# A change to a kernel

A Trainium2 kernel in raw Bass. Each change is traced through the code before it is run; then its result is given, and at the end why.

## The inputs

From the reference program:

~~~python
D_MODEL = 1024
BATCH = 1
SEQ = 256
DEPTH = 2
N_A_LAYERS = DEPTH // 2
N_B_LAYERS = DEPTH - N_A_LAYERS
D_FF = ((8 * D_MODEL // 3) + 127) // 128 * 128
CONV_WIDTH = 31
HEAD_DIM = 128
N_HEADS = D_MODEL // HEAD_DIM
MOBA_BLOCK = 256
MOBA_TOPK = 3
Q_CHUNK = 32
RMS_EPS = 1e-6
LN_EPS = 1e-5
MACARON_WEIGHT = 0.5
NEG_INF = -1e30
GRID_W = 64
NORM_EPS = 1e-6
NA_HEADS = 8
NA_HEAD_DIM = 64
NA_WIDTH = NA_HEADS * NA_HEAD_DIM
NA_KH_MAX = 8
NA_KW = 16
SSD_D_INNER = D_MODEL
SSD_HEAD_DIM = 64
SSD_HEADS = SSD_D_INNER // SSD_HEAD_DIM
SSD_GROUPS = 4
SSD_STATE = 128
SSD_CONV = 4
SSD_CHUNK = 128
SSD_CONV_DIM = SSD_D_INNER + 2 * SSD_GROUPS * SSD_STATE
DT_MIN = 0.001
DT_MAX = 0.1
EVEN_SPLITS = [NA_WIDTH, 2 * NA_WIDTH, 3 * NA_WIDTH,
               3 * NA_WIDTH + SSD_D_INNER,
               3 * NA_WIDTH + SSD_D_INNER + SSD_CONV_DIM]
EVEN_IN_WIDTH = 3 * NA_WIDTH + SSD_D_INNER + SSD_CONV_DIM + 2 * SSD_HEADS
EVEN_MIX_WIDTH = NA_WIDTH + SSD_D_INNER
def setup_inputs(seed=0):
    out = dict(first_inputs(seed))
    for name, value in second_inputs(seed + 1).items():
        if name != "x":
            out[name + "_2"] = value
    return out
def setup_inputs(seed=0):
    import zlib
    import numpy as np
    out = dict(_drawn_inputs(seed))
    spreads = {}
    factors = {'ffn_norm_post': 3.133,
     'kv_norm': 3.862,
     'even_mix_norm_2': 4.556,
     'na_q_norm_2': 8.0,
     'na_k_norm_2': 8.0,
     'na_rel_bias_2': 8.0,
     'ssd_conv_b_2': 8.0,
     'ssd_D_2': 200.0,
     'ssd_out_norm_2': 6.736,
     'odd_mix_norm_2': 8.0,
     'gqa_q_norm_2': 8.0,
     'gqa_k_norm_2': 8.0,
     'ffn_norm_2': 5.234}
    for name, (base, spread) in spreads.items():
        noise = np.random.default_rng([zlib.crc32(name.encode()), seed]).standard_normal(out[name].shape)
        drawn = base * np.exp(spread * noise) if base else spread * noise
        out[name] = __import__('jax').numpy.asarray(drawn.astype(out[name].dtype))
    for name, factor in factors.items():
        out[name] = (out[name] * factor).astype(out[name].dtype)
    return out
~~~

## The kernel

This version passes the check below. Parts that the changes do not touch are left out, as marked.

~~~python
from contextlib import ExitStack
import numpy as np
import concourse.bass as bass
from concourse import mybir
F32 = mybir.dt.float32
F32R = mybir.dt.float32r
ACT = mybir.ActivationFunctionType
ALU = mybir.AluOpType
AX = mybir.AxisListType
D = 1024
FF = 2816
NJ = FF // 256
RAW = 7
RING = 5
TAPS = 31
NGAIN = 3
BIG = 1.0e33
NEG = -1.0e30
GAINS = (["pre00", "post00", "mixpre0", "lng", "lnb", "mixpost0", "pre01", "post01", "pre10", "post10",
          "kv", "mixpre1", "mixpost1", "pre11", "post11", "evenmix", "ssdnorm", "ffn0", "oddmix", "ffn1"])
CST = {}
COLS = {}
def _layout(table, items):
    at = 0
    for name, n in items:
        table[name] = (at, n)
        at += n
    return at
N_CST = _layout(CST, [("ident", 128), ("tf", 128), ("tb", 128), ("ones", 128), ("mf", 128), ("mb", 128),
                      ("dm", 512), ("sel", 18), ("win", 128), ("cos", 128), ("sin", 128)])
N_KEEP = 128
N_COLS = _layout(COLS, [("dw", 8 * TAPS), ("dwb", 8), ("cw", 64), ("cb", 16), ("wdt", 256)])
def constants():
    c = np.zeros((128, N_CST), np.float32)
    def put(name, v):
        a, n = CST[name]
        c[:, a:a + n] = v.reshape(128, n)
    i = np.arange(128)
    put("ident", np.eye(128))
    put("tf", (i[:, None] <= i[None, :]))
    put("tb", (i[:, None] >= i[None, :]))
    put("ones", np.ones((128, 128)))
    put("mf", np.where(i[:, None] <= i[None, :], 0.0, NEG))
    put("mb", np.where(i[:, None] >= i[None, :], 0.0, NEG))
    q = i[:, None, None] + 128 * np.arange(2)[None, :, None]
    k = np.arange(256)[None, None, :]
    head = np.arange(16)
    put("sel", np.concatenate([i[:, None] % 16 == head, i[:, None] // 16 % 2 == 0, i[:, None] // 16 % 2 == 1], axis=1))
    put("dm", np.where(k <= q, q - k, BIG))
    cq = i % 64
    st = np.clip(cq - 8, 0, 48)
    kc = np.arange(64)
    inside = (kc[None] >= st[:, None]) & (kc[None] < st[:, None] + 16)
    put("win", np.stack([inside, np.where(inside, 0.0, NEG)], axis=1))
    t = i[:, None] + 128 * np.arange(2)[None, :]
    freqs = (np.float32(10000.0) ** (-np.arange(0, 32, 2, dtype=np.float32) / np.float32(32))).astype(np.float32)
    ang = np.concatenate([(t // 64).astype(np.float32)[:, :, None] * freqs,
                          (t % 64).astype(np.float32)[:, :, None] * freqs], axis=-1)
    put("cos", np.repeat(np.cos(ang), 2, axis=-1))
    s = np.repeat(np.sin(ang), 2, axis=-1)
    s[:, :, 0::2] *= -1.0
    put("sin", s)
    return c
def pack_stream(i):
    out = []
    def cols(w, spans):
        w = np.concatenate([w[:, a:b] for a, b in spans], axis=1)
        v = w.reshape(2, 4, 128, 512).transpose(0, 2, 1, 3).reshape(2, 128, 2048)
        out.extend([v[0], v[1]])
    def rows(w, r0):
        out.append(w[r0:r0 + 256].reshape(2, 128, 1024).transpose(1, 0, 2).reshape(128, 2048))
    def ffn(wgu, wd):
        for j in range(NJ):
            cols(wgu, [(256 * j, 256 * j + 256), (FF + 256 * j, FF + 256 * j + 256)])
            if j:
                rows(wd, 256 * (j - 1))
        rows(wd, 256 * (NJ - 1))
# ... lines 78 to 98 left out
    for j in (2, 0, 1):
        cols(i["odd_w_qkv_2"][0], [(512 * j, 512 * j + 512)])
    for j in range(4):
        rows(i["odd_w_out_2"][0], 256 * j)
    ffn(i["ffn_w13_2"][1], i["ffn_w2_2"][1])
    return np.stack(out)
def pack_rows(i):
    a, b = i["ffn_norm_pre"], i["ffn_norm_post"]
    v = {"pre00": a[0, 0], "post00": b[0, 0], "pre01": a[0, 1], "post01": b[0, 1],
         "pre10": a[1, 0], "post10": b[1, 0], "pre11": a[1, 1], "post11": b[1, 1],
         "mixpre0": i["mix_norm_pre"][0], "mixpre1": i["mix_norm_pre"][1],
         "mixpost0": i["mix_norm_post"][0], "mixpost1": i["mix_norm_post"][1],
         "lng": i["conv_ln_g"][0], "lnb": i["conv_ln_b"][0], "kv": i["kv_norm"],
         "evenmix": i["even_mix_norm_2"][0], "ssdnorm": i["ssd_out_norm_2"][0],
         "ffn0": i["ffn_norm_2"][0], "ffn1": i["ffn_norm_2"][1], "oddmix": i["odd_mix_norm_2"][0]}
    return np.stack([v[n] for n in GAINS])
SMALL = {}
N_SMALL = _layout(SMALL, [("naq", 64), ("nak", 64), ("gq", 64), ("gk", 64), ("dtb", 32), ("alog", 32), ("dskip", 16)])
def pack_small(i):
    return np.concatenate([i["na_q_norm_2"][0], i["na_k_norm_2"][0], i["gqa_q_norm_2"][0], i["gqa_k_norm_2"][0],
                           i["ssd_dt_bias_2"][0].ravel(), i["ssd_A_log_2"][0].ravel(), i["ssd_D_2"][0]])[None]
def pack_cols(i):
    def tiles(v, n):
        return v.reshape(-1, n, 128).transpose(2, 1, 0).reshape(128, -1)
    wdt = i["even_w_in_2"][0][:, 4608:4640].reshape(8, 128, 32).transpose(1, 0, 2).reshape(128, 256)
    return np.concatenate([tiles(i["conv_w_dw"][0], 8), tiles(i["conv_b_dw"], 8), tiles(i["ssd_conv_w_2"][0], 16),
                           tiles(i["ssd_conv_b_2"], 16), wdt], axis=1)
def pack_bias(i):
    return np.concatenate([i["conv_b_in"][0].reshape(2, 4, 256).transpose(1, 0, 2).ravel(), i["conv_b_out"][0]])[None]
def build(nc, x_in, w_in, rows_in, small_in, cols_in, bias_in, rpb_in, cst_in, out, stop=None):
    ctx = ExitStack()
    with ctx:
        def sb(name, shape, dt=F32, stack=ctx):
            return stack.enter_context(nc.sbuf_tensor(name, shape, dt))
        sems = {}
        counts = {}
        def sem(key):
            sems[key] = ctx.enter_context(nc.semaphore("s_" + key))
            counts[key] = 0
            return key
# ... lines 139 to 141 left out
        passed = {e: {} for e in engines}
        def wait(e, *toks):
            for tok in toks:
                if tok is None:
                    continue
                key, n = tok
                if passed[e].get(key, 0) < n:
                    engines[e].wait_ge(sems[key], n)
                    passed[e][key] = n
        def signal(key, ins, n=1):
            counts[key] += n
            ins.then_inc(sems[key], n)
            return (key, counts[key])
        def A(after, out_, in_, func, **kw):
            wait("act", *after)
            return signal("act", nc.scalar.activation(out_, in_, func, **kw))
        def V(after, op, *a, **kw):
            wait("dve", *after)
            return signal("dve", op(*a, **kw))
        def G(after, op, *a, **kw):
            wait("pool", *after)
            return signal("pool", op(*a, **kw))
        TT, TS, STT = nc.vector.tensor_tensor, nc.vector.tensor_scalar, nc.vector.scalar_tensor_tensor
        def load(e, key, dst, src, after=()):
            wait(e, *after)
            return signal(key, engines[e].dma_start(dst, src), 16)
        def MM(o, l, r, start, stop, skip=False):
            return nc.tensor.matmul(o, l, r, start=start, stop=stop, skip_group_check=skip)
        def mm3(o, lh, ll, rh, rl, start, stop):
            MM(o, lh, rh, start, False)
            MM(o, lh, rl, False, False)
            return MM(o, ll, rh, False, stop)
        def done(ins):
            return signal("pe", ins)
        def spread(ap, at, n):
            dims = [list(d) for d in ap.ap]
            return bass.AP(tensor=ap.tensor, offset=ap.offset, ap=dims[:at] + [[0, n]] + dims[at:])
        ps = ctx.enter_context(nc.psum_tensor("ps", [128, 4096], F32))
        emptied = {b: [] for b in range(8)}
        def bank(b, n=1):
            return ps[:, 512 * b:512 * (b + n)]
        def after_emptied(*bs):
            for b in bs:
                wait("pe", *emptied[b])
                emptied[b] = []
        with ExitStack() as same:
# ... lines 188 to 191 left out
        xTh = sb("xTh", [128, 8, 2, 128], F32R)
        xTl = sb("xTl", [128, 8, 2, 128], F32R)
        gains = sb("gains", [128, NGAIN, D])
        xn = sb("xn", [128, 2, D])
        tmp = sb("tmp", [128, D])
        ident = sb("ident", [128, 128])
        cols = sb("cols", [128, N_COLS])
        small = sb("small", [128, N_SMALL])
        st = sb("st", [128, 512])
        mhalf = sb("mhalf", [128, 8])
# ... lines 202 to 204 left out
        for n in range(NGAIN):
            sem(f"gain{n}")
        for n in ("x0", "x1", "ident", "cols", "small", "bias", "cst", "out", "nab0", "nab1"):
            sem(n)
        at = [0]
        def stat(n=1):
            a = at[0]
            at[0] += n
            assert at[0] <= 512
            return st[:, a:a + n]
        t_half = G([], nc.gpsimd.memset, mhalf[:, :], -0.5)
        t_one = G([], nc.gpsimd.memset, ones1[:, :], 1.0)
        x_v = x_in.rearrange("(t p) d -> p t d", p=128)
        t_x = [load("act", f"x{t}", x[:, t, :], x_v[:, t, :]) for t in range(2)]
        t_ident = load("act", "ident", ident[:, :], cst_in[:, 0:128])
        t_cols = load("act", "cols", cols[:, :], cols_in)
        n_pieces = w_in.shape[0]
        fetched, landed, split_done, multiplied = [0], {}, {}, {}
        def fetch():
            while fetched[0] < n_pieces and (fetched[0] < RAW or fetched[0] - RAW in multiplied):
                p = fetched[0]
                after = [multiplied[p - RAW]] if p >= RAW else []
                landed[p] = load("sp", f"raw{p % RAW}", raw[:, p % RAW, :], w_in[p], after)
                fetched[0] += 1
        n_split = [0]
        hi_done = {}
        def split_hi():
            p = n_split[0]
            fetch()
            after = [multiplied[p - RING]] if p >= RING else []
            hi_done[p] = A([landed[p], *after], wh[:, p % RING, :], raw[:, p % RAW, :], ACT.Copy)
        def split_lo():
            p = n_split[0]
            split_done[p] = V([hi_done[p]], TT, wl[:, p % RAW, :], raw[:, p % RAW, :], wh[:, p % RING, :].bitcast(F32), ALU.subtract)
            n_split[0] += 1
        def split():
            split_hi()
            split_lo()
        def room():
            fetch()
            return n_split[0] in landed and (n_split[0] < RING or n_split[0] - RING in multiplied)
        def top_up(n=RING):
            while n and room():
                split()
                n -= 1
        t_small = load("sp", "small", small[:, :], spread(small_in[0, :], 0, 128))
        g_at, g_tok, gain_applied = [0], {}, {}
        def gain_to(n):
            while g_at[0] < min(n, len(GAINS)):
                i = g_at[0]
                after = gain_applied[i - NGAIN] if i >= NGAIN else []
                g_tok[i] = load("sp", f"gain{i % NGAIN}", gains[:, i % NGAIN, :], spread(rows_in[i, :], 0, 128), after)
                g_at[0] += 1
        def gain(name):
            i = GAINS.index(name)
            return gains[:, i % NGAIN, :], g_tok[i], i
        def gain_next():
            while g_at[0] < len(GAINS) and g_at[0] - NGAIN in gain_applied:
                gain_to(g_at[0] + 1)
# ... lines 264 to 267 left out
        def take(n):
            p = piece[0]
            piece[0] += n
            while n_split[0] < p + n:
                split()
            return p
        def parts(p, k):
            return (wh[:, p % RING, :].rearrange("p (k n) -> p k n", k=k),
                    wl[:, p % RAW, :].rearrange("p (k n) -> p k n", k=k))
        def wcols(p):
            return parts(p, 4)
        def wrows(p):
            return parts(p, 2)
        def project(p, t, b, act, act_tok, bias=None, mid=None):
            wait("pe", *act_tok[t])
            after_emptied(b)
            if bias is not None:
                MM(bank(b), ones1[0:1, :], bias, True, False)
            for half in range(2):
                wait("pe", split_done[p + half])
                H, L = wcols(p + half)
                for k in range(4):
# ... lines 290 to 295 left out
                if half == 0 and mid:
                    mid()
                    wait("pe", *act_tok[t])
            return tok
        def project_t(p, act, act_tok, b0):
            wait("pe", *act_tok[0], *act_tok[1], split_done[p], split_done[p + 1])
            toks = []
            for n in range(4):
# ... lines 304 to 307 left out
                for kk in range(8):
                    H, L = wcols(p + kk // 4)
# ... lines 310 to 317 left out
        def down(p, t, lhs, first, last_, toks=()):
            wait("pe", split_done[p], *toks)
            if first:
                after_emptied(2 * t, 2 * t + 1)
            H, L = wrows(p)
# ... lines 323 to 332 left out
        xn_turned = [[], []]
        tmp_added = [[]]
        def rstd(tok, ss, mul, add, n=1):
            v, r = stat(n), stat(n)
            g = G([tok], nc.gpsimd.tensor_scalar, v, ss, mul, add, ALU.mult, ALU.add)
            return G([g, t_half], nc.gpsimd.tensor_tensor, r, v, mhalf[:, 0:n], ALU.pow), r
# ... lines 339 to 354 left out
        def transposed(src, n, b, after):
            wait("pe", t_ident, *after)
            after_emptied(b)
            for k in range(n):
                m = nc.tensor.transpose(bank(b)[:, 128 * k:128 * k + 128], src(k), ident[:, :])
            return done(m)
        def hilo(b, src, dh, dl, tok, after=()):
            h = A([tok, *after], dh, src, ACT.Copy)
            v = V([h], TT, dl, src, dh.bitcast(F32), ALU.subtract)
            emptied[b] = [v]
            return v
        def flip(t, src, tok, act, after=()):
            toks = []
            for b in range(2):
                tr = transposed(lambda k: src[:, 512 * b + 128 * k:512 * b + 128 * k + 128], 4, 6 + b, [tok])
                s = bank(6 + b).rearrange("p (k n) -> p k n", k=4)
                toks.append(hilo(6 + b, s, act[0][:, 4 * b:4 * b + 4, t, :], act[1][:, 4 * b:4 * b + 4, t, :], tr, after))
            return tr, toks
        def norm_stat(t):
            ss = stat()
            s = A([x_tok[t], *xn_turned[t]], xn[:, t, :], x[:, t, :], ACT.Square, accum_out=ss)
            return rstd(s, ss, 1.0 / D, 1e-6)
        xn_ready = [None, None]
        x_stats = [None, None]
        def pre_scale(t, name, stats=None):
            g, rs = stats or norm_stat(t)
            x_stats[t] = (g, rs)
            ga, gt, gi = gain(name)
            xn_ready[t] = V([g, gt, x_tok[t]] + xn_turned[t], STT, xn[:, t, :], x[:, t, :], rs, ga, ALU.mult, ALU.mult)
            gain_applied[gi] = [xn_ready[t]]
        def pre_turn(t, act, after=()):
            tr, toks = flip(t, xn[:, t, :], xn_ready[t], act, after)
            xn_turned[t] = [tr]
            return toks
        xT = (xTh, xTl)
        ready = [None, None]
        xT_multiplied = [[]]
        def ffn(tag, ph_w, post_name, half, pre_name):
            ph = ExitStack()
            with ph:
# ... lines 395 to 399 left out
                def act_of(j, t, b, tok):
                    a = bank(b)
                    s = A([tok, *hb_turned.get((j - 2, t), ()), *ph_w], sg[:, j % 2, t, :], a[:, 0:256], ACT.Silu)
                    h_tok[j, t] = V([s], TT, hb[:, j % 2, t, :], sg[:, j % 2, t, :], a[:, 256:512], ALU.mult)
                    emptied[b] = [h_tok[j, t]]
                def turn(j, ts):
                    b = 6 + (j + ts[0]) % 2
                    after_emptied(b)
                    wait("pe", t_ident, *[h_tok[j, t] for t in ts])
                    for ft in range(2):
                        for t in ts:
# ... lines 411 to 420 left out
                def dn(j, p, t):
                    tok = down(p, t, lambda k: (hTh[:, j % 2, k, t, :], hTl[:, j % 2, k, t, :]), j == 0,
                               j == NJ - 1, [hT_tok[j, t]])
                    if t == 1:
                        hT_multiplied[j] = [tok]
                    return tok
# ... lines 427 to 443 left out
                def close(t):
                    tok = project(p, t, 4 + t, xT, ready)
                    act_of(j, t, 4 + t, tok)
                    if t == 1:
                        xT_multiplied[0] = [tok]
                    dn(j - 1, p + 2, t)
                    turn(j, [t])
                    top_up(1)
                    return dn(j, p + 3, t)
                seam(close, post_name, half, pre_name)
        def seam(close, post_name, half, pre_name):
            for t in range(2):
                tok = close(t)
                if t == 1 and pre_name:
                    ready[0] = pre_turn(0, xT, xT_multiplied[0])
                    top_up(1)
                post(t, tok, post_name, half)
                if t == 1:
                    top_up(1)
                if pre_name:
                    pre_scale(t, pre_name)
            gain_next()
        def turn1():
            ready[1] = pre_turn(1, xT, xT_multiplied[0])
        def pair(act, act_ready, between, taken, later=None, bias=None, fresh=2):
            p = take(2)
            for t in range(2):
                for j in range(2):
                    if t == 0 and j == 1:
                        take(2)
                    b = 4 * (1 - t) + j
                    tok = project(p + 2 * j, t, b, act, act_ready, bias(j) if bias else None,
                                  (between, later)[t] if j else None)
                    taken(j, t, b, tok)
                    top_up(fresh)
        def write_out():
            for t in range(2):
                tk = load("sp", "out", out.rearrange("(t p) d -> p t d", p=128)[:, t, :], x[:, t, :], [x_tok[t]])
            wait("sp", tk)
            for key in counts:
                if counts[key]:
                    wait("sp", (key, counts[key]))
        def bounds():
            return list(ready[0])
        for t in range(2):
            pre_scale(t, "pre00")
            top_up(1)
        ready[0] = pre_turn(0, xT)
        ph0 = ExitStack()
        ctx.enter_context(ph0)
        brow = sb("brow", [1, 3072], F32, ph0)
        t_b = load("act", "bias", brow[:, :], bias_in)
        ffn("a", [], "post00", True, "mixpre0")
        if stop == "ffn0":
            return write_out()
        ph = ExitStack()
        with ph:
            PADL = TAPS - 1
            W = PADL + 256
            uT = sb("uT", [128, 8, W], F32, ph)
            ca = sb("ca", [128, 8, 256], F32, ph)
            sg = sb("csg", [128, 2, 2, 256], F32, ph)
            ub = sb("cub", [128, 2, 2, 256], F32, ph)
            ya = sb("ya", [128, 2, D], F32, ph)
            e0 = bounds()
            t_z = G(e0, nc.gpsimd.memset, uT[:, :, 0:PADL], 0.0)
            wait("pe", t_b, t_one)
            ub_turned = {}
            dw0, dwb = COLS["dw"][0], COLS["dwb"][0]
            ca_tok = {}
            diag = sb("cdg", [128, 8, 128], F32, ph)
            odd = sb("cod", [128, 256], F32, ph)
            prod = sb("cpr", [128, 2, 256], F32, ph)
            odd_added, diag_multiplied = [[]], {}
            taps, u_turned, n_diag = [], {}, [0]
            def tap_column(c, k):
                return cols[:, dw0 + TAPS * c + k:dw0 + TAPS * c + k + 1]
            def vector_tap(c, k, sums):
                if k == TAPS:
                    ca_tok[c] = V([sums[0], sums[1]], TT, ca[:, c, :], ca[:, c, :], odd[:, :], ALU.add)
                    odd_added[0] = [ca_tok[c]]
                    return
                src, dst = uT[:, c, k:k + 256], (ca[:, c, :], odd[:, :])[k % 2]
                first = [t_z, t_cols, *e0, u_turned[c // 2]]
                if k == 0:
                    v = V(first, TS, dst, src, tap_column(c, k), cols[:, dwb + c:dwb + c + 1], ALU.mult, ALU.add)
                elif k == 1:
                    v = V([*first, *odd_added[0]], TS, dst, src, tap_column(c, k), None, ALU.mult)
                else:
                    v = V([sums[k % 2]], STT, dst, src, tap_column(c, k), dst, ALU.mult, ALU.add)
                sums[k % 2] = v
            def tap_some(n):
                for args in taps[:n]:
                    vector_tap(*args)
                del taps[:n]
            def conv_pool(c):
                first, added = [t_z, t_cols, *e0, u_turned[c // 2]], {}
                for k in range(TAPS):
                    src = uT[:, c, k:k + 256]
                    if k == 0:
                        g = G(first, nc.gpsimd.tensor_scalar, ca[:, c, :], src, tap_column(c, k),
                              cols[:, dwb + c:dwb + c + 1], ALU.mult, ALU.add)
                    else:
                        m = G([*first, *added.get(k - 2, ())], nc.gpsimd.tensor_scalar, prod[:, k % 2, :], src,
                              tap_column(c, k), None, ALU.mult)
                        g = G([m, g], nc.gpsimd.tensor_tensor, ca[:, c, :], ca[:, c, :], prod[:, k % 2, :], ALU.add)
                        added[k] = [g]
                ca_tok[c] = g
            def conv_diagonal(c):
                b = 2 + c // 2 % 2
                after_emptied(b)
                wait("pe", t_z, u_turned[c // 2])
                for k in range(TAPS):
                    n = n_diag[0]
                    n_diag[0] += 1
                    d = A([t_ident, t_cols, *e0, *diag_multiplied.get(n - 8, ())], diag[:, n % 8, :], ident[:, :],
                          ACT.Copy, scale=tap_column(c, k))
                    wait("pe", d)
                    tok = done(MM(bank(b)[:, 0:256], diag[:, n % 8, :], uT[:, c, k:k + 256], k == 0, k == TAPS - 1))
                    diag_multiplied[n] = [tok]
                ca_tok[c] = A([tok], ca[:, c, :], bank(b)[:, 0:256], ACT.Identity, bias=cols[:, dwb + c:dwb + c + 1])
                emptied[b] = [ca_tok[c]]
            def conv_part(j, e):
                u_turned[j] = e
                sums = [None, None]
                taps.extend((2 * j, k, sums) for k in range(TAPS + 1))
                if j == 0:
                    conv_pool(1)
                else:
                    conv_diagonal(2 * j + 1)
            u_tok = {}
            def glu(j, t, b, tok):
                a = bank(b)
                s = A([tok, *ub_turned.get((j - 2, t), ()), *e0], sg[:, j % 2, t, :], a[:, 256:512], ACT.Sigmoid)
                u_tok[j, t] = V([s], TT, ub[:, j % 2, t, :], sg[:, j % 2, t, :], a[:, 0:256], ALU.mult)
                emptied[b] = [u_tok[j, t]]
            def conv_in(j):
                b = 6 + j % 2
                after_emptied(b)
                wait("pe", u_tok[j, 0], u_tok[j, 1])
                for c in range(2):
                    for t in range(2):
                        m = nc.tensor.transpose(bank(b)[:, 256 * c + 128 * t:256 * c + 128 * t + 128],
                                                ub[:, j % 2, t, 128 * c:128 * c + 128], ident[:, :])
                tr = done(m)
                ub_turned[j, 0] = ub_turned[j, 1] = [tr]
                e = A([tr, *e0], uT[:, 2 * j:2 * j + 2, PADL:W], bank(b).rearrange("p (c n) -> p c n", c=2), ACT.Copy)
                emptied[b] = [e]
                return e
            pair(xT, ready, turn1, glu, lambda: conv_part(0, conv_in(0)), lambda j: brow[:, 512 * j:512 * j + 512])
            tap_some(8)
            p = take(4)
            for j in (2, 3):
                for t in range(2):
                    tok = project(p + 2 * j - 4, t, 4 + t, xT, ready, brow[:, 512 * j:512 * j + 512],
                                  None if t else lambda: conv_part(j - 1, conv_in(j - 1)))
                    glu(j, t, 4 + t, tok)
                    tap_some(14)
                    top_up(1)
            conv_part(3, conv_in(3))
            tap_some(len(taps))
            xT_multiplied[0] = [tok]
            lg, lgt, lgi = gain("lng")
            lb, lbt, lbi = gain("lnb")
            centred = []
            for t in range(2):
                after_emptied(2 * t, 2 * t + 1)
                for c in range(8):
                    wait("pe", ca_tok[c])
                    m = nc.tensor.transpose(bank(2 * t, 2)[:, 128 * c:128 * c + 128], ca[:, c, 128 * t:128 * t + 128],
                                            ident[:, :])
                tr = done(m)
                bs, mv, nm = stat(12), stat(2), stat()
                for h in range(2):
                    b = V([tr], nc.vector.bn_stats, bs[:, 6 * h:6 * h + 6], bank(2 * t + h))
                b = V([b], nc.vector.bn_aggr, mv, bs)
                g, r = rstd(b, mv[:, 1:2], 1.0, 1e-5)
                centred.append((g, r, mv, nm))
            for t in range(2):
                g, r, mv, nm = centred[t]
                n = V([g], STT, nm, mv[:, 0:1], -1.0, r, ALU.mult, ALU.mult)
                a = A([n, *e0], ya[:, t, :], bank(2 * t, 2), ACT.Identity, bias=nm, scale=r)
                emptied[2 * t] = emptied[2 * t + 1] = [a]
                centred[t] = a
            for t in range(2):
                v = V([centred[t], lgt], TT, ya[:, t, :], ya[:, t, :], lg, ALU.mult)
                v = V([v, lbt], TT, ya[:, t, :], ya[:, t, :], lb, ALU.add)
                gain_applied[lgi] = gain_applied[lbi] = [v]
                a = A([v, *xn_turned[t]], xn[:, t, :], ya[:, t, :], ACT.Silu)
                tr, ready[t] = flip(t, xn[:, t, :], a, xT, xT_multiplied[0])
                xn_turned[t] = [tr]
            gain_next()
            p = take(4)
            def close(t):
                wait("pe", *ready[t])
                after_emptied(2 * t, 2 * t + 1)
                for h in range(2):
                    MM(bank(2 * t + h), ones1[0:1, :], brow[:, 2048 + 512 * h:2560 + 512 * h], True, False)
                for q in range(4):
                    wait("pe", split_done[p + q])
                    H, L = wrows(p + q)
                    for k in range(2):
                        kk = 2 * q + k
                        for h in range(2):
                            m = mm3(bank(2 * t + h), xTh[:, kk, t, :], xTl[:, kk, t, :], H[:, k, 512 * h:512 * h + 512],
                                    L[:, k, 512 * h:512 * h + 512], False, kk == 7)
                    tok = done(m)
                    if t == 1:
                        multiplied[p + q] = tok
                        if q in (1, 2):
                            top_up(1)
                if t == 1:
                    xT_multiplied[0] = [tok]
                return tok
# ... lines 658 to 665 left out
        def attention(tag, ph, n_pairs, M, W, q_of, k_of, v_of, v_tok, bias, oT, e0, beside):
            sc = sb(f"sc{tag}", [128, 3, 2, 2, 256], F32, ph)
            PT = sb(f"PT{tag}", [128, 2, 2, 2, 256], F32, ph)
# ... lines 669 to 671 left out
            def scores(i):
                u, s = i % 3, 2 * (i % 2)
                after_emptied(s, s + 1)
                for t in range(2):
                    for hh in range(2):
                        l, lt = q_of(2 * i + hh, t)
                        r, rt = k_of(2 * i + hh, W[t])
                        wait("pe", *lt, *rt)
                        m = MM(bank(s + hh)[:, 256 * t:256 * t + W[t]], l, r, True, True)
                tok = done(m)
                after = [tok, *p_turned.get(i - 3, ()), *e0]
                bufs_of, biased, peak, tops = {}, {}, {}, []
                for t in range(2):
                    P = sc[:, u, t, :, 0:W[t]]
                    S = bank(s, 2).rearrange("p (h t n) -> p h t n", h=2, t=2)[:, :, t, 0:W[t]]
# ... lines 687 to 698 left out
            def scaled(parts_of):
                toks = []
                for P, _, _, sm, rc, a in parts_of:
                    r = V([a], nc.vector.reciprocal, rc, sm)
                    for hh in range(2):
                        v = V([r], TS, P[:, hh, :], P[:, hh, :], rc[:, hh:hh + 1], None, ALU.mult)
                    toks.append(v)
                return toks
            def turned(i, toks):
                s, u = i % 2, i % 3
                pt = []
                for kk in range(2):
                    ts = [t for t in range(2) if W[t] > 128 * kk]
                    after_emptied(4 + kk)
                    wait("pe", *toks)
                    for hh in range(2):
                        for t in ts:
# ... lines 716 to 727 left out
            def values(i, pt):
                s, ob = i % 2, 6 + i % 2
                after_emptied(ob)
                wait("pe", *v_tok)
                for hh in range(2):
                    o = bank(ob)[:, 256 * hh:256 * hh + 256] if M == 128 else bank(ob)[64 * hh:64 * hh + 64, 0:256]
                    for kk in range(2):
                        e, lo = pt[kk]
                        wait("pe", e)
                        m = MM(o[:, lo:256], v_of(2 * i + hh, kk), PT[:, s, kk, hh, lo:256], kk == 0, kk == 1)
                tok = done(m)
# ... lines 739 to 746 left out
            def stat2(t, s):
                a = 12 * s + 6 * t
                return bufs[:, a:a + 2], bufs[:, a + 2:a + 4], bufs[:, a + 4:a + 6]
# ... lines 750 to 767 left out
        def close_with(p, o_tok, first_act=None):
            def close(t):
                for q in range(4):
                    tok = down(p + q, t, lambda k: (xTh[:, 2 * q + k, t, :], xTl[:, 2 * q + k, t, :]),
                               q == 0 and first_act is None, q == 3, o_tok[t])
                    if t == 1 and q in (1, 2):
                        top_up(1)
                if t == 1:
                    xT_multiplied[0] = [tok]
                return tok
            return close
        ph = ExitStack()
        with ph:
# ... lines 781 to 790 left out
            def keep_v(j, t, b, tok):
                v_tok.append(A([tok, *e0], vv[:, t, 512 * j:512 * j + 512], bank(b), ACT.Copy))
                emptied[b] = [v_tok[-1]]
            qready = [None, None]
            def q_scale():
                turn1()
                for t in range(2):
                    pre_scale(t, "mixpre1", x_stats[t])
            def q_turned(t):
                qready[t] = pre_turn(t, (qh, ql), e0)
            pair(xT, ready, q_scale, keep_v, lambda: q_turned(0))
            gain_next()
            def heads_t(toks, j, dst, act, tok, scale, b0):
                p = take(2)
                for n, m in enumerate(project_t(p, act, tok, b0)):
                    h = 4 * j + 2 * n
                    e = A([m, *e0], dst[:, h:h + 2, :], bank(b0 + n).rearrange("p (h n) -> p h n", h=2), ACT.Copy, scale=scale)
                    emptied[b0 + n] = [e]
                    toks[h] = toks[h + 1] = e
# ... lines 810 to 815 left out
            def heads_q(j, b0):
                heads_t(q_tok, j, qT, (qh, ql), qready, float(128 ** -0.5), b0)
                top_up(2)
            heads_q(0, 4)
            def alibi(i, t, P, S, after):
                n = P.shape[2]
                for hh in range(2):
                    v = V([t_dm, *after], STT, P[:, hh, :], dm[:, t, 0:n], -float(2.0 ** -(2 * i + hh + 1)), S[:, hh, :],
                          ALU.mult, ALU.add)
                return v
# ... lines 826 to 833 left out
        if stop == "ffn11":
            return write_out()
        def head_norm(src, n, gname, dst, tok, after, mul, add):
            ss, v, r = stat(n), stat(n), stat(n)
            src3 = src.rearrange("p (h d) -> p h d", d=64)
# ... lines 839 to 849 left out
        with ph:
# ... lines 851 to 859 left out
            with ph2:
# ... lines 861 to 875 left out
                def qk_norm(j, t, b, tok):
                    mul, add = (1.0 / 64, 1e-6) if j else (1.0, 64e-6)
                    name = "nak" if j else "naq"
                    v1, v2 = head_norm(bank(b), 8, name, qn[:, j, t, :].rearrange("p (h d) -> p h d", d=64),
                                          tok, e0, mul, add)
                    emptied[b] = [v1]
                    qk_normed[j, t] = v2
                def qk_turn(j, t):
                    dst = kTn if j else qTn
                    b = 6 + (j + t) % 2
                    tr = transposed(lambda k: qn[:, j, t, 128 * k:128 * k + 128], 4, b, [qk_normed[j, t]])
                    e = A([tr, *e0], dst[:, :, 128 * t:128 * t + 128], bank(b).rearrange("p (k n) -> p k n", k=4), ACT.Copy)
                    emptied[b] = [e]
                    qk_tok[j, t] = e
# ... lines 890 to 892 left out
                def nab_load(i):
                    for r in range(4):
                        for j in range(4):
                            off = 2 * i * 465 + (j - r + 7) * 31 - 48
                            src = bass.AP(tensor=rpb_in.tensor, offset=off, ap=[[1, 64], [465, 2], [1, 64]])
                            dst = nabr[64 * (r % 2):64 * (r % 2) + 64, r // 2, :, 64 * j:64 * j + 64]
                            nab_in[i] = load("sp", f"nab{i % 2}", dst, src, [*e0, *nab_read.get(i - 1, ())])
                def nab_mask(i):
                    s, tok = i % 2, nab_in[i]
                    for t in range(2):
                        B = nabr[:, t, :, :]
                        rev = bass.AP(tensor=B.tensor, offset=B.offset + 63, ap=[list(B.ap[0]), [64, 8], [-1, 64]])
                        N8 = nab[:, s, t, :, :].rearrange("p h (j c) -> p (h j) c", c=64)
                        g = G([tok, t_win, *xn_turned[s]], nc.gpsimd.tensor_tensor, N8, rev, spread(win[:, 0, :], 1, 8), ALU.mult)
                        nab_win[i, t] = G([g], nc.gpsimd.tensor_tensor, N8, N8, spread(win[:, 1, :], 1, 8), ALU.add)
                    nab_read[i] = [g]
# ... lines 909 to 912 left out
                after_emptied(6)
                wait("pe", t_cols)
                for t in range(2):
                    for k in range(8):
# ... lines 917 to 965 left out
                def gate(n):
                    j, t, b = n // 2, n % 2, 6 + n % 2
                    if t == 0:
                        zp[0] = take(2)
                    gt = project(zp[0], t, b, xT, ready)
                    z = A([gt, *e0], zs[:, t, 512 * j:512 * j + 512], bank(b), ACT.Copy)
                    emptied[b] = [z]
                    z_in[t].append(z)
                    xT_multiplied[0] = [gt]
# ... lines 975 to 988 left out
                def gate_silu():
                    for t in range(2):
                        z_tok[t].append(A(z_in[t], zs[:, t, :], zs[:, t, :], ACT.Silu))
                def nabias(i, t, P, S, after):
                    v = V([*after, nab_win[i, t]], TT, P, nab[:, i % 2, t, :, :], S, ALU.add)
                    nab_added[i] = [v]
                    xn_turned[i % 2] = [v]
                    if t == 1 and i < 2:
                        nab_mask(i + 2)
                        if i == 0:
                            nab_load(3)
                    return v
# ... lines 1001 to 1018 left out
            TF, TB, ON, MF, MB = (tri[:, i, :] for i in range(5))
# ... lines 1020 to 1028 left out
            t_a2 = V([v_a, *e1], nc.vector.tensor_copy, a2.rearrange("p (m u h) -> p m u h", u=2, h=16),
                     spread(d[1].rearrange("p (m h) -> p m h", h=16), 2, 2))
            wait("pe", t_tri, t_a2)
            for r in range(2):
                T = (TF, TB)[r]
# ... lines 1034 to 1053 left out
            for s in range(2):
                after_emptied(4, 5)
                wait("pe", *[xc_tok[c] for c in range(8, 16)])
                for g in range(4):
                    m = MM(bank(4 + g // 2)[:, 256 * (g % 2):256 * (g % 2) + 256], xc[:, 8 + g, 128 * s:128 * s + 128],
# ... lines 1059 to 1074 left out
            def blocks(l):
                return [(0, 0), (1, 0), (1, 1)] if l == 0 else [(0, 0), (0, 1), (1, 1)]
            def decays(u):
                l, q = u // 4, u % 4
                for i, (r, s) in enumerate(blocks(l)):
                    bk, M, g = (3 * u + i) % 4, Mx[3 * (u % 2) + i], 64 * r + 32 * l
                    after_emptied(bk)
                    wait("pe", t_trir, t_rows)
                    if s == l:
                        MM(bank(bk), trir[:, 0, :], spread(trir[:, 1 + r, :], 1, 4), True, False)
# ... lines 1085 to 1092 left out
            def outputs(u):
                l, q = u // 4, u % 4
                b = 4 + 2 * l + q // 2
                if q % 2 == 0:
                    after_emptied(b)
                wait("pe", *[m_tok[u, i] for i in range(3)], *xd_tok.values())
                for h in range(4):
                    for i, (r, s) in enumerate(blocks(l)):
# ... lines 1101 to 1147 left out
        with ph:
# ... lines 1149 to 1157 left out
            cs = sb("cs", [128, 2, 2, 64], F32, ph)
# ... lines 1159 to 1162 left out
            for m, name in enumerate(("gq", "gk")):
# ... lines 1164 to 1167 left out
                t_gcs = V([], TT, gcs[:, m, 1, :, :].rearrange("p t (m u) -> p t m u", u=2),
                          cs[:, 1, :, :].rearrange("p t (m u) -> p t m u", u=2), turned64, ALU.mult)
            def rope(m, src, n, t, dst, tok):
                a, b = r1[:, 0:64 * n].rearrange("p (h d) -> p h d", d=64), r2[:, 0:64 * n].rearrange("p (h d) -> p h d", d=64)
                sw = bass.AP(tensor=src.tensor, offset=src.offset + 1, ap=[list(src.ap[0]), [64, n], [2, 32], [-1, 2]])
                v2 = G([tok, t_gcs, *rf[0], *e0], nc.gpsimd.tensor_tensor, b.rearrange("p h (m u) -> p h m u", u=2), sw,
                       spread(gcs[:, m, 1, t, :].rearrange("p (m u) -> p m u", u=2), 1, n), ALU.mult)
                v1 = V([tok, t_gcs, *rf[0], *e0], TT, a, src, spread(gcs[:, m, 0, t, :], 1, n), ALU.mult)
                for dd in dst:
                    v = V([v1, v2], TT, dd, a, b, ALU.add)
                rf[0] = [v]
                return v
            qg_tok, qg_rope = {}, {}
            def q_norm(j, t, b, tok):
                dst = qg[:, t, 512 * j:512 * j + 512].rearrange("p (h d) -> p h d", d=64)
                v1, _ = head_norm(bank(b), 8, None, dst, tok, e0, 1.0, 64e-6)
                emptied[b] = [v1]
                qg_rope[j, t] = rope(0, dst, 8, t, [dst], v1)
            def q_turn(j, t):
                b = 6 + t
                tr = transposed(lambda k: qg[:, t, 512 * j + 128 * k:512 * j + 128 * k + 128], 4, b, [qg_rope[j, t]])
                e = A([tr, *e0], qTg[:, 4 * j:4 * j + 4, 128 * t:128 * t + 128], bank(b).rearrange("p (k n) -> p k n", k=4), ACT.Copy)
                emptied[b] = [e]
                qg_tok[j, t] = e
            kg_tok, v_tok, kg_rope = [], [], {}
            def kv_norm(t, b, tok):
                dst = kg[:, t, :].rearrange("p (h d) -> p h d", d=64)
                v1, _ = head_norm(bank(b)[:, 0:256], 4, None, dst, tok, e0, 1.0 / 64, 1e-6)
                a = A([v1, *e0], vg[:, t, :], bank(b)[:, 256:512], ACT.Copy)
                v_tok.append(a)
                emptied[b] = [a]
                kg_rope[t] = rope(1, dst, 4, t, [kd[:, t, :, 0, :], kd[:, t, :, 1, :]], v1)
            def kv_turn(t):
                tr = transposed(lambda k: kd[:, t, k, :, :].rearrange("p a d -> p (a d)"), 4, 6 + t, [kg_rope[t]])
                e = A([tr, *e0], kTg[:, :, 128 * t:128 * t + 128], bank(6 + t).rearrange("p (k n) -> p k n", k=4), ACT.Copy)
                emptied[6 + t] = [e]
                kg_tok.append(e)
            pair(xT, ready, turn1, lambda j, t, b, tok: q_norm(0, t, b, tok) if j else kv_norm(t, b, tok), fresh=0)
            p1 = take(2)
            def q_second(t, b, mid=None):
                tok = project(p1, t, b, xT, ready, None, mid)
                q_norm(1, t, b, tok)
                xT_multiplied[0] = [tok]
# ... lines 1211 to 1224 left out
def kernel(**inputs):
# ... lines 1226 to 1239 left out
    args = [nc.dram_tensor(k, a.shape, mybir.dt.from_np(a.dtype), kind="ExternalInput").ap() for k, a in arrays.items()]
    out = nc.dram_tensor("out_x", (256, D), F32, kind="ExternalOutput").ap()
# ... lines 1242 to 1245 left out
~~~

## The check

Each version is built for the chip and then run in the instruction-level simulator with its race detector on. The run must end, and the outputs must be finite and agree with the reference within bounds. A version can fail by a data race, a semaphore race, a deadlock, NaN or inf, wrong values, a read of memory that it has not written, or a refusal by the build. The simulator fills memory that was never written with NaN and refuses most reads of bytes that still belong to an earlier tile. The race detector takes semaphore waits and drains, with what follows from them, as order. Queue order serves between TensorE's matmuls and transposes, except in the row-tile case below; on another engine it does not order a compute instruction's write after an earlier compute instruction's read, whatever the distance. It also counts as data races, when nothing orders them, two engines on one PSUM bank and 32-partition quadrant, reads included; two matmuls from different row tiles of one tiling mode into one bank and quadrant; and two Pool instructions in which different Q7 cores both read or both write the same 16 partitions, the cores being counted from each operand's start partition. A wait on an engine's compute instruction covers its earlier compute instructions. Most reads of SBUF or PSUM bytes last written under another tensor's name are refused, padding included.

## Change 1, to the kernel above

~~~diff
--- before.py
+++ after.py
@@ -16,7 +16,7 @@
 NGAIN = 3
 BIG = 1.0e33
 NEG = -1.0e30
-GAINS = (["pre00", "post00", "mixpre0", "lng", "lnb", "mixpost0", "pre01", "post01", "pre10", "post10",
+GAINS = (["pre00", "post00", "mixpre0", "mixpost0", "pre01", "post01", "pre10", "post10",
           "kv", "mixpre1", "mixpost1", "pre11", "post11", "evenmix", "ssdnorm", "ffn0", "oddmix", "ffn1"])
 CST = {}
 COLS = {}
@@ -29,7 +29,7 @@
 N_CST = _layout(CST, [("ident", 128), ("tf", 128), ("tb", 128), ("ones", 128), ("mf", 128), ("mb", 128),
                       ("dm", 512), ("sel", 18), ("win", 128), ("cos", 128), ("sin", 128)])
 N_KEEP = 128
-N_COLS = _layout(COLS, [("dw", 8 * TAPS), ("dwb", 8), ("cw", 64), ("cb", 16), ("wdt", 256)])
+N_COLS = _layout(COLS, [("dw", 8 * TAPS), ("dwb", 8), ("cw", 64), ("cb", 16), ("wdt", 256), ("lng", 8), ("lnb", 8)])
 def constants():
     c = np.zeros((128, N_CST), np.float32)
     def put(name, v):
@@ -108,7 +108,7 @@
          "pre10": a[1, 0], "post10": b[1, 0], "pre11": a[1, 1], "post11": b[1, 1],
          "mixpre0": i["mix_norm_pre"][0], "mixpre1": i["mix_norm_pre"][1],
          "mixpost0": i["mix_norm_post"][0], "mixpost1": i["mix_norm_post"][1],
-         "lng": i["conv_ln_g"][0], "lnb": i["conv_ln_b"][0], "kv": i["kv_norm"],
+         "kv": i["kv_norm"],
          "evenmix": i["even_mix_norm_2"][0], "ssdnorm": i["ssd_out_norm_2"][0],
          "ffn0": i["ffn_norm_2"][0], "ffn1": i["ffn_norm_2"][1], "oddmix": i["odd_mix_norm_2"][0]}
     return np.stack([v[n] for n in GAINS])
@@ -122,7 +122,8 @@
         return v.reshape(-1, n, 128).transpose(2, 1, 0).reshape(128, -1)
     wdt = i["even_w_in_2"][0][:, 4608:4640].reshape(8, 128, 32).transpose(1, 0, 2).reshape(128, 256)
     return np.concatenate([tiles(i["conv_w_dw"][0], 8), tiles(i["conv_b_dw"], 8), tiles(i["ssd_conv_w_2"][0], 16),
-                           tiles(i["ssd_conv_b_2"], 16), wdt], axis=1)
+                           tiles(i["ssd_conv_b_2"], 16), wdt,
+                           tiles(i["conv_ln_g"], 8), tiles(i["conv_ln_b"], 8)], axis=1)
 def pack_bias(i):
     return np.concatenate([i["conv_b_in"][0].reshape(2, 4, 256).transpose(1, 0, 2).ravel(), i["conv_b_out"][0]])[None]
 def build(nc, x_in, w_in, rows_in, small_in, cols_in, bias_in, rpb_in, cst_in, out, stop=None):
@@ -215,8 +216,9 @@
         t_half = G([], nc.gpsimd.memset, mhalf[:, :], -0.5)
         t_one = G([], nc.gpsimd.memset, ones1[:, :], 1.0)
         x_v = x_in.rearrange("(t p) d -> p t d", p=128)
-        t_x = [load("act", f"x{t}", x[:, t, :], x_v[:, t, :]) for t in range(2)]
+        t_x = [load("act", "x0", x[:, 0, :], x_v[:, 0, :])]
         t_ident = load("act", "ident", ident[:, :], cst_in[:, 0:128])
+        t_x.append(load("act", "x1", x[:, 1, :], x_v[:, 1, :]))
         t_cols = load("act", "cols", cols[:, :], cols_in)
         n_pieces = w_in.shape[0]
         fetched, landed, split_done, multiplied = [0], {}, {}, {}
@@ -485,10 +487,11 @@
                     wait("sp", (key, counts[key]))
         def bounds():
             return list(ready[0])
-        for t in range(2):
-            pre_scale(t, "pre00")
-            top_up(1)
+        pre_scale(0, "pre00")
         ready[0] = pre_turn(0, xT)
+        top_up(2)
+        pre_scale(1, "pre00")
+        top_up(2)
         ph0 = ExitStack()
         ctx.enter_context(ph0)
         brow = sb("brow", [1, 3072], F32, ph0)
@@ -514,6 +517,8 @@
             diag = sb("cdg", [128, 8, 128], F32, ph)
             odd = sb("cod", [128, 256], F32, ph)
             prod = sb("cpr", [128, 2, 256], F32, ph)
+            SHARED = 14
+            shared = [None]
             odd_added, diag_multiplied = [[]], {}
             taps, u_turned, n_diag = [], {}, [0]
             def tap_column(c, k):
@@ -522,6 +527,9 @@
                 if k == TAPS:
                     ca_tok[c] = V([sums[0], sums[1]], TT, ca[:, c, :], ca[:, c, :], odd[:, :], ALU.add)
                     odd_added[0] = [ca_tok[c]]
+                    if c == 6:
+                        ca_tok[6] = V([shared[0]], TT, ca[:, c, :], ca[:, c, :], bank(6)[:, 0:256], ALU.add)
+                        emptied[6] = [ca_tok[6]]
                     return
                 src, dst = uT[:, c, k:k + 256], (ca[:, c, :], odd[:, :])[k % 2]
                 first = [t_z, t_cols, *e0, u_turned[c // 2]]
@@ -549,24 +557,27 @@
                         g = G([m, g], nc.gpsimd.tensor_tensor, ca[:, c, :], ca[:, c, :], prod[:, k % 2, :], ALU.add)
                         added[k] = [g]
                 ca_tok[c] = g
-            def conv_diagonal(c):
-                b = 2 + c // 2 % 2
-                after_emptied(b)
-                wait("pe", t_z, u_turned[c // 2])
-                for k in range(TAPS):
+            def diagonals(c, dst, first):
+                for k in range(first, TAPS):
                     n = n_diag[0]
                     n_diag[0] += 1
                     d = A([t_ident, t_cols, *e0, *diag_multiplied.get(n - 8, ())], diag[:, n % 8, :], ident[:, :],
                           ACT.Copy, scale=tap_column(c, k))
                     wait("pe", d)
-                    tok = done(MM(bank(b)[:, 0:256], diag[:, n % 8, :], uT[:, c, k:k + 256], k == 0, k == TAPS - 1))
+                    tok = done(MM(dst, diag[:, n % 8, :], uT[:, c, k:k + 256], k == first, k == TAPS - 1))
                     diag_multiplied[n] = [tok]
+                return tok
+            def conv_diagonal(c):
+                b = 2 + c // 2 % 2
+                after_emptied(b)
+                wait("pe", t_z, u_turned[c // 2])
+                tok = diagonals(c, bank(b)[:, 0:256], 0)
                 ca_tok[c] = A([tok], ca[:, c, :], bank(b)[:, 0:256], ACT.Identity, bias=cols[:, dwb + c:dwb + c + 1])
                 emptied[b] = [ca_tok[c]]
             def conv_part(j, e):
                 u_turned[j] = e
                 sums = [None, None]
-                taps.extend((2 * j, k, sums) for k in range(TAPS + 1))
+                taps.extend((2 * j, k, sums) for k in range(TAPS + 1) if j < 3 or k < SHARED or k == TAPS)
                 if j == 0:
                     conv_pool(1)
                 else:
@@ -600,41 +611,51 @@
                     glu(j, t, 4 + t, tok)
                     tap_some(14)
                     top_up(1)
+            A([], stat(), mhalf[:, 0:1], ACT.Silu)
             conv_part(3, conv_in(3))
+            after_emptied(6)
+            shared[0] = diagonals(6, bank(6)[:, 0:256], SHARED)
             tap_some(len(taps))
             xT_multiplied[0] = [tok]
-            lg, lgt, lgi = gain("lng")
-            lb, lbt, lbi = gain("lnb")
-            centred = []
+            normed = [None, None]
             for t in range(2):
                 after_emptied(2 * t, 2 * t + 1)
-                for c in range(8):
-                    wait("pe", ca_tok[c])
-                    m = nc.tensor.transpose(bank(2 * t, 2)[:, 128 * c:128 * c + 128], ca[:, c, 128 * t:128 * t + 128],
-                                            ident[:, :])
-                tr = done(m)
+            turned = [None, None]
+            for cs in ((0, 1, 2, 3, 4, 5, 7), (6,)):
+                for t in range(2):
+                    for c in cs:
+                        wait("pe", ca_tok[c])
+                        m = nc.tensor.transpose(bank(2 * t, 2)[:, 128 * c:128 * c + 128],
+                                                ca[:, c, 128 * t:128 * t + 128], ident[:, :])
+                    turned[t] = done(m)
+            lg0, lb0 = COLS["lng"][0], COLS["lnb"][0]
+            for t in range(2):
                 bs, mv, nm = stat(12), stat(2), stat()
                 for h in range(2):
-                    b = V([tr], nc.vector.bn_stats, bs[:, 6 * h:6 * h + 6], bank(2 * t + h))
+                    b = V([turned[t]], nc.vector.bn_stats, bs[:, 6 * h:6 * h + 6], bank(2 * t + h))
                 b = V([b], nc.vector.bn_aggr, mv, bs)
                 g, r = rstd(b, mv[:, 1:2], 1.0, 1e-5)
-                centred.append((g, r, mv, nm))
-            for t in range(2):
-                g, r, mv, nm = centred[t]
                 n = V([g], STT, nm, mv[:, 0:1], -1.0, r, ALU.mult, ALU.mult)
                 a = A([n, *e0], ya[:, t, :], bank(2 * t, 2), ACT.Identity, bias=nm, scale=r)
                 emptied[2 * t] = emptied[2 * t + 1] = [a]
-                centred[t] = a
-            for t in range(2):
-                v = V([centred[t], lgt], TT, ya[:, t, :], ya[:, t, :], lg, ALU.mult)
-                v = V([v, lbt], TT, ya[:, t, :], ya[:, t, :], lb, ALU.add)
-                gain_applied[lgi] = gain_applied[lbi] = [v]
-                a = A([v, *xn_turned[t]], xn[:, t, :], ya[:, t, :], ACT.Silu)
-                tr, ready[t] = flip(t, xn[:, t, :], a, xT, xT_multiplied[0])
-                xn_turned[t] = [tr]
-            gain_next()
+                normed[t] = a
+            def conv_turn(t):
+                toks = []
+                for b in range(2):
+                    tr = transposed(lambda k: ya[:, t, 512 * b + 128 * k:512 * b + 128 * k + 128], 4, 6 + b, [normed[t]])
+                    u = xn[:, t, 512 * b:512 * b + 512].rearrange("p (k n) -> p k n", k=4)
+                    for k in range(4):
+                        c = 4 * b + k
+                        a = A([tr, t_cols, *xn_turned[t]], u[:, k, :], bank(6 + b)[:, 128 * k:128 * k + 128], ACT.Silu,
+                              bias=cols[:, lb0 + c:lb0 + c + 1], scale=cols[:, lg0 + c:lg0 + c + 1])
+                    emptied[6 + b] = [a]
+                    h = A([a, *xT_multiplied[0]], xTh[:, 4 * b:4 * b + 4, t, :], u, ACT.Copy)
+                    toks.append(V([h], TT, xTl[:, 4 * b:4 * b + 4, t, :], u, xTh[:, 4 * b:4 * b + 4, t, :].bitcast(F32), ALU.subtract))
+                xn_turned[t] = toks
+                return toks
             p = take(4)
             def close(t):
+                ready[t] = conv_turn(t)
                 wait("pe", *ready[t])
                 after_emptied(2 * t, 2 * t + 1)
                 for h in range(2):
~~~

### Trace

1. The hunks in order.
- `GAINS` loses "lng" and "lnb": the slots `i % NGAIN` shift.
- `COLS` gains "lng" and "lnb", 8 columns each; `cols` grows by 64 bytes per partition.
- `pack_rows` drops the two rows; `pack_cols` appends `tiles(conv_ln_g, 8)` and `tiles(conv_ln_b, 8)`.
- The loads on "act" become x0, ident, x1, cols.
- Prologue: `pre_turn(0)` moves ahead of `pre_scale(1)`; `top_up(2)` runs twice.
- `SHARED = 14`; for `c == 6` an extra VectorE add reads `bank(6)[:, 0:256]`.
- `diagonals` is factored out of `conv_diagonal`; the taps for `j == 3` are cut to `k < 14` and `k == TAPS`.
- New `A([], stat(), mhalf[:, 0:1], ACT.Silu)`; diagonals for channel 6 go into bank 6.
- The transposes of `ca` are reordered; `conv_turn` applies gain, bias and Silu out of banks 6 and 7 into `xn`, then `xTh`, `xTl`; `close` calls it.

2. Gains and columns. "mixpost0" moves from index 5 to index 3, slot 0, the slot of "pre00". Its load waits `gain_applied[0]`. When is it issued? `gain_next()` at the end of the first `seam` finds 0, 1 and 2 in `gain_applied` and issues 3, 4 and 5, by which time `gain_applied[0]` is the `pre_scale(1, "pre00")` token, which covers t = 0 on the same engine. Lines 264 to 267 and `post` are left out. `tiles(v, 8)` on a (1, 1024) array puts channel `128c + p` at partition p, column c, the layout of "dwb". After the transpose of `ya[:, t, 512b + 128k:...]`, partition p is channel `128(4b + k) + p`, and `c = 4 * b + k` agrees.

3. Loads and prologue. Each load keeps its own semaphore ("x0", "ident", "x1", "cols"), each counted to 16. Four splits, pieces 0 to 3, stay under `RING = 5`, and `room()` guards them. `pre_scale(1)` writes `xn[:, 1]` while TensorE reads `xn[:, 0]`: different bytes. `pre_turn(0)` waits `xn_ready[0]` and `t_ident` through `transposed`. Nothing is opened here.

4. The new Silu on `mhalf`. It reads `mhalf[:, 0:1]` with an empty wait list. The only writer is `t_half = G([], nc.gpsimd.memset, mhalf[:, :], -0.5)`. Is ScalarE ordered behind it? The first `rstd` issues `G([g, t_half], ...)`; `pre_scale(0)` waits that token on VectorE; `flip` makes TensorE wait `xn_ready[0]`; `hilo` makes ScalarE wait `tr`. That chain of waits precedes this instruction on ScalarE. The other users of `mhalf` are GpSimd reads. The output is a fresh `stat()` column with no reader. The total of `at[0]` against 512 cannot be formed, as `post`, `head_norm` and `attention` are partly left out; the growth is one column.

5. Channel 6 arithmetic. VectorE runs k = 0..13: even k into `ca[:, 6]` with the bias at k = 0, odd k into `odd`. TensorE runs k = 14..30, with `start` at k = 14 and `stop` at k = 30. 14 + 17 = 31 taps. All taps of `j == 3` are queued by `conv_part(3, ...)` and drained only by `tap_some(len(taps))`, after `shared[0]` is set. `n_diag` runs 0..30 (c = 3), 31..61 (c = 5), 62..92 (c = 7), 93..109 (c = 6); n = 93 uses slot 5 and waits `diag_multiplied[85]`. TensorE's read of `uT[:, 6]` follows `wait("pe", t_z, u_turned[3])` in `conv_diagonal(7)`. `after_emptied(6)` waits the copy `e` of `conv_in(2)`; `conv_in(3)` uses bank 7. The sum is right and bank 6 is free.

6. The extra add. The two adjacent VectorE instructions are
`ca_tok[c] = V([sums[0], sums[1]], TT, ca[:, c, :], ca[:, c, :], odd[:, :], ALU.add)` and
`ca_tok[6] = V([shared[0]], TT, ca[:, c, :], ca[:, c, :], bank(6)[:, 0:256], ALU.add)`.
Call the first token dve = N. The first writes `ca[:, 6, :]`; the second reads and rewrites those 1024 bytes per partition. The second waits only on the "pe" semaphore. Does `shared[0]` follow from dve = N? The matmul at k = 30 waits the ScalarE copy `d` for n = 109, and behind it `emptied[6]`, `t_z`, `u_turned[3]`. All of those were issued before `tap_some(len(taps))`, so no TensorE or ScalarE wait up to that point names N. Has VectorE passed N? `passed["dve"]["dve"]` stands at the k = 13 token, N − 1, from the first add's own wait. No instruction and no drain stand between the two. Every other accumulation in this function names its predecessor, as in `V([sums[k % 2]], STT, ...)`. The Trainium skill, "VectorE: DVE Perf Modes", states that the per-instruction drain does not make a same-engine read after a write safe, and that consecutive instructions without a semaphore read stale data. The check grants queue order to TensorE alone. The read of `ca[:, 6, :]` is therefore unordered against the write at N, on every schedule. The operands are legal: one PSUM input, one SBUF input.

7. Transposes of `ca`. Banks 0 to 3 are released by `after_emptied(2t, 2t + 1)`; bank 2 waits `ca_tok[5]`, bank 3 `ca_tok[7]`. Channel 6 goes last, to columns 768..895 of the pair, behind `ca_tok[6]`. `turned[0]` is the channel 6 transpose at t = 0; VectorE then reads banks 0 and 1 while TensorE writes bank 3. `bn_stats` to the ScalarE read of the same banks is ordered through `bn_aggr`, `rstd` and `n`. No bank is shared without a wait.

8. `conv_turn`. At t = 0, b = 0 the transposes wait `normed[0]` and `emptied[6] = [ca_tok[6]]`; b = 1 waits the copy of `conv_in(3)`. Only ScalarE reads banks 6 and 7, and `emptied[6 + b] = [a]` is its last read. The Silu waits `xn_turned[t]`, TensorE's earlier read of `xn`. `h` waits `a` and `xT_multiplied[0]`, which is still the last `project` token because `conv_part` binds its own `tok`. At t = 1 the writes go to `xTh[:, :, 1, :]` while `close(0)` reads `[:, :, 0, :]`. Silu is func(scale·x + bias) with per-partition columns, equal to the removed gain, bias and Silu. The removed block carried the waits `lgt`, `lbt` and a `gain_next()`; step 2 shows index 3 already issued.

9. `seam` after the change. `close(1)` sets `ready[1]`, then `pre_turn(0)` overwrites `xT[:, :, 0]` behind `xT_multiplied[0]`, the last matmul of `close(1)`. `pre_scale(0)` waits `xn_turned[0]`, now two VectorE tokens that follow `h`. Each wait names an instruction already issued, so no cycle forms.

10. Weighing. The one fault found on the printed lines is the add of step 6: a read and write of `ca[:, 6, :]` directly behind a write on VectorE, with no wait on that write. It is certain on every schedule and lies early, in the convolution phase. A refusal by the `stat` assertion or by the builder over the pointer-operand Silu would come sooner, but the printed lines do not show one. The forecast is a data race.

Verdict before the run: it fails with a data race (chance of passing: 10 in 100).

### Result

The version failed with a data race.

~~~text
RaceCondition: Single-core race (core 0)
READ(ca) without proper synchronization with prior op WRITE(ca) which is DVE instruction #214, but this READ is only synchronized with DVE instructions through #213.
Prior Instruction I-2498 : DVE TensorTensor wait:S[s_dve]>=213 out=[dt.float32@ca_set+1536:[[2048, 128], [1, 256]]] in=[dt.float32@ca_set+1536:[[2048, 128], [1, 256]], dt.float32@cod_set:[[256, 128], [1, 256]]] op=AluOpType.add  update:S[s_dve]++1
Current Instruction I-2500 : DVE TensorTensor wait:S[s_pe]>=216 out=[dt.float32@ca_set+1536:[[2048, 128], [1, 256]]] in=[dt.float32@ca_set+1536:[[2048, 128], [1, 256]], dt.float32@ps_set+3072:[[4096, 128], [1, 256]]] op=AluOpType.add  update:S[s_dve]++1
~~~

## Trying a fix

Step 6 of the trace found this fault: DVE #214 is its dve = N, the add of `odd` into `ca` at offset 1536 = 6 × 256, and I-2500 is the `bank(6)` add, which waits only s_pe >= 216. The repair must supply a wait on `ca_tok[c]` or an explicit drain between the two adds.

~~~diff
--- before.py
+++ after.py
@@ -529,5 +529,5 @@
                     odd_added[0] = [ca_tok[c]]
                     if c == 6:
-                        ca_tok[6] = V([shared[0]], TT, ca[:, c, :], ca[:, c, :], bank(6)[:, 0:256], ALU.add)
+                        ca_tok[6] = V([ca_tok[c], shared[0]], TT, ca[:, c, :], ca[:, c, :], bank(6)[:, 0:256], ALU.add)
                         emptied[6] = [ca_tok[6]]
                     return
~~~

The second add now waits for the VectorE token of the first, so its read and its rewrite of `ca[:, 6, :]` are both ordered. That token is issued just before, so no cycle can form. The new risk is only what the first race hid: the transposes across banks 0 to 3, `conv_turn`, the shifted gain slots, or a total in left-out lines. The trace found those paths ordered, which leaves a moderate risk. Chance of passing: 83 in 100.

The patched version passed the check.

The run confirms the cure for the check; the patched version was not run on a chip. The new wait supplies the missing order and gives up no part of the change, and no other printed place needs it. The forecast counts "a total in left-out lines" among what the first race hid, but the `stat` assertion runs at build, which the failing version had already passed. Nor had the trace settled that total: step 4 could not form it.

## Why change 1 failed

The rule comes from the check: on VectorE queue order does not serve, so a read is ordered after a write by a semaphore wait or a drain, with what follows from them. In the original kernel the add of `odd[:, :]` was the last writer of `ca[:, c, :]`, and its reader stood behind `wait("pe", ca_tok[c])`.

A chip is exposed too (not run). The Trainium skill, "VectorE: DVE Perf Modes", reports stale reads between consecutive VectorE instructions with no semaphore. Its measured cases read a per-partition statistic or the tail just written, whereas here both adds walk the same 256 columns, so which elements would be stale, if any, is not settled.

The trace in hindsight. The forecast was right, and step 6 decided it. One clause of step 8 is false: `conv_part` binds no `tok`; `conv_diagonal` and `diagonals` bind their own. The step's conclusion, that `xT_multiplied[0]` is still the last `project` token, holds.

Step 2 rested on left-out lines (264 to 267, `post`), and step 4 could not form the `stat` total. The first run reaching the simulator settles that total and the builder's acceptance of the Silu with pointer `scale` and `bias`. The patched version, which differs in one wait, passed, which settles for the check the gain slots, the `mhalf` read, banks 6 and 7 and `conv_turn`. The trace named no second fault, and none showed.

To carry over. When a change appends a second in-place accumulation to a tile on VectorE, check that it is ordered after the preceding write to those bytes as well as after the new operand's producer. A wait or a drain must supply each order, directly or through what another wait already implies; queue order on that engine does not.
